# Trunk layer with gated convolution, pooling and Fourier branches, then feed-forward

A Trainium2 kernel in Tile, and a series of changes to it. Each change is traced through the code, then its result is given.

The kernel keeps activations transposed, eight tiles of 128 channels by 1280 tokens, and splits the fp32 operands of its large products into a high and a low F32R part, so that each such product is three matmuls accumulated in PSUM. `Weights` streams weight units through small rings of raw, high and low tiles, while the activations live in tags of the `big` pool with fixed slot counts: 16 for "R", 8 for "F", 2 for "q" and 3 for "s". In the Fourier branch the generators `position_dft` and `channel_dft` are advanced by hand inside a block where PE, DVE, Activation and Pool keep the order of the code. `gate_mult` multiplies each result `y` by its gate in place, and `gate_add` adds it to `M[m]`, which is then split for the output projection. Data dependences and slot releases are turned into waits automatically, so when every slot of its tag is held, a tile's first write waits until an earlier tile of its tag has had its last reader.

## The inputs

The reference program's inputs, by name, type and shape:

~~~text
x_prompt: float32 [1, 256, 1024]
x_sample: float32 [1, 1024, 1024]
p_prompt: float32 [1, 1, 256, 256]
p_sample: float32 [1, 1, 1024, 256]
norm_mix_g: float32 [1, 1024]
w_in: float32 [1, 1024, 7168]
b_gate: float32 [1, 3072]
pool_w: float32 [1, 4, 256, 256]
pool_scale: float32 [1, 1024]
conv_w: float32 [1, 31, 1024]
conv_b: float32 [1, 1024]
conv_ln_g: float32 [1, 1024]
conv_ln_b: float32 [1, 1024]
conv_out_w: float32 [1, 1024, 1024]
fnet_w: float32 [1, 4, 256, 256]
w_o: float32 [1, 1024, 1024]
norm_ff_g: float32 [1, 1024]
w_ff1: float32 [1, 1024, 4096]
w_ff2: float32 [1, 4096, 1024]
norm_ple_g: float32 [1, 1024]
w_ple_gate: float32 [1, 1024, 1024]
w_ple_proj: float32 [1, 256, 1024]
final_norm_g: float32 [1024]
~~~

## The kernel

This version passes the check below. Parts that the changes do not touch are left out, as marked.

~~~python
from collections import deque
import numpy as np
import concourse.bass as bass
import concourse.tile as tile
from concourse import mybir
F32 = mybir.dt.float32
F32R = mybir.dt.float32r
AF = mybir.ActivationFunctionType
ALU = mybir.AluOpType
P = 128
KT = 8
S = 1024
R = 256
T = S + R
SLOT = 1288
WIDE = 1328
GAP = 15
TAPS = 31
CW = S + GAP + R
NB = ((0, 512), (512, 512), (1024, 256))
EW, OW = 642, 638
EPS = 1e-6
V_GMIX, V_GFF, V_GPLE, V_GFIN, V_BG, V_PS, V_CB, V_LG, V_LB, V_CWT = 0, 8, 16, 24, 32, 56, 64, 72, 80, 88
NV = V_CWT + KT * TAPS
NEDGE = 4 * 40
NCONST = NV + P + 10 + 1 + 4 + NEDGE
class Weights:
    def __init__(self, nc, pool, units):
        self.nc, self.pool, self.units = nc, pool, units
        self.raw, self.split = {}, {}
        self.loaded = self.prepared = self.at = 0
    def load(self, upto, parts=1):
        todo = []
        while self.loaded < min(upto, len(self.units)):
            i = self.loaded
            if self.units[i][1] is not None:
                self.raw[i] = self.pool.tile([P, 1024], F32, tag="wr", bufs=2, name=f"wr{i}")
# ... lines 38 to 46 left out
    def load_into(self, tiles):
        for t in tiles:
            self.nc.sync.dma_start(out=t[:, :1024], in_=self.units[self.loaded][1])
            self.raw[self.loaded] = t[:, :1024]
            self.loaded += 1
    def prepare_parts(self, parts):
        raw = self.raw.pop(self.prepared)
        hi, lo = self.operands()
        for c in range(0, 1024, 1024 // parts):
            cols = slice(c, c + 1024 // parts)
            self.nc.vector.tensor_copy(out=hi[:, cols], in_=raw[:, cols])
            self.nc.vector.tensor_tensor(out=lo[:, cols], in0=raw[:, cols], in1=hi[:, cols].bitcast(F32),
                                         op=ALU.subtract)
            yield
    def operands(self):
        i = self.prepared
        self.prepared += 1
        self.split[i] = tuple(self.pool.tile([P, 1024], F32R, tag=t, bufs=3, name=f"{t}{i}") for t in ("wh", "wl"))
        return self.split[i]
    def prepare(self, upto):
        nc = self.nc
        while self.prepared < min(upto, len(self.units)):
            i = self.prepared
            self.load(i + 1)
            raw = self.raw.pop(i)
            eng = self.units[i][0]
            hi, lo = self.operands()
            if eng in "dq":
                nc.vector.tensor_copy(out=hi, in_=raw)
            else:
                nc.scalar.activation(out=hi, in_=raw, func=AF.Copy)
            (nc.gpsimd if eng in "pq" else nc.vector).tensor_tensor(
                out=lo, in0=raw, in1=hi[:, :].bitcast(F32), op=ALU.subtract)
    def next(self, ahead=2, loads=3):
        i = self.at
        self.at += 1
        self.prepare(i + 1 + ahead)
        self.load(i + loads + ahead)
        return self.split.pop(i)
def trunk_tile(tc, nc, a):
    from contextlib import ExitStack
    with ExitStack() as ctx:
        _trunk(ctx, tc, nc, a)
def _trunk(ctx, tc, nc, a):
    cp = ctx.enter_context(tc.tile_pool(name="const", bufs=1))
    wp = ctx.enter_context(tc.tile_pool(name="wts", bufs=2))
    bp = ctx.enter_context(tc.tile_pool(name="big", bufs=1))
    dp = ctx.enter_context(tc.tile_pool(name="spill", bufs=1, space=bass.MemoryType.DRAM))
    pm = ctx.enter_context(tc.tile_pool(name="pm", bufs=2, space=bass.MemoryType.PSUM))
    pq = ctx.enter_context(tc.tile_pool(name="pq", bufs=2, space=bass.MemoryType.PSUM))
    ctx.enter_context(tc.manual_schedule(engines={mybir.EngineType.SP}))
    dve, act, pe, pool, sp = nc.vector, nc.scalar, nc.tensor, nc.gpsimd, nc.sync
    BUFS = dict(R=16, F=8, v=2, c=2, q=2, s=3)
    count = [0]
    def slot(tag, dt=F32, name="x"):
        count[0] += 1
        cols = WIDE if tag in "vc" else SLOT
        return bp.tile([P, cols], dt, tag=tag, bufs=BUFS[tag], name=f"{name}{count[0]}")
    def spill(cols, name):
        count[0] += 1
        return dp.tile([P, cols], F32, tag=f"{name}{count[0]}", name=f"d_{name}{count[0]}")
    def mm_psum():
        count[0] += 1
        return pm.tile([P, 1536], F32, tag="mm", name=f"mm{count[0]}")
    def sm_psum():
        count[0] += 1
        return pq.tile([P, 512], F32, tag="sm", name=f"sm{count[0]}")
    def f32(ap):
        return ap.bitcast(F32)
    cst = cp.tile([P, NCONST], F32, name="cst")
# ... lines 117 to 126 left out
    mean_col = cp.tile([P, 1], F32, name="mean_col")
    dve.memset(mean_col, 1.0 / 1024.0)
    def vec(base, i):
        return cst[:, base + i:base + i + 1]
    bg = deque()
    def pump(budget):
        while bg and budget > 0:
            try:
                budget -= next(bg[0])
            except StopIteration:
                bg.popleft()
    def drain():
        pump(1e9)
    def passes(ps, w, x, wc, xo, blocks, first, last, between=None):
        (wh, wl), (xh, xl) = w, x
        for n, (ww, xx) in enumerate(((wh, xh), (wh, xl), (wl, xh))):
            for po, xb, size in blocks:
                ins = pe.matmul(ps[:, po:po + size], ww[:, wc:wc + P], xx[:, xo + xb:xo + xb + size],
                                start=first and n == 0, stop=last and n == 2)
                if between:
                    next(between, None)
        return ins
    TB = tuple((b, b, n) for b, n in NB)
    def mtile(ps, w, xs, wcs, blocks=TB, xo=0, first=True, last=True):
        for j, (x, wc) in enumerate(zip(xs, wcs)):
            passes(ps, w, x, wc, xo, blocks, first and j == 0, last and j == len(xs) - 1)
    def split(src, tag, name, cols=T, lo_tag=None, eng=dve):
        hi = slot(tag, dt=F32R, name=name + "h")
        lo = slot(lo_tag or tag, dt=F32R, name=name + "l")
        act.activation(out=hi[:, :cols], in_=src[:, :cols], func=AF.Copy)
        eng.tensor_tensor(out=lo[:, :cols], in0=src[:, :cols], in1=f32(hi[:, :cols]), op=ALU.subtract)
        return hi, lo
    def token_rsqrt(ss, lo=0, hi=T):
        n = (hi - lo) // P
        pc = sm_psum()
        for _ in token_sums(pc, ss, lo, hi):
            pass
        return rsqrt_of(pc, n)
    def token_sums(pc, ss, lo=0, hi=T):
        for j in range((hi - lo) // P):
            pe.matmul(pc[:, j:j + 1], ss[:, lo + j * P:lo + (j + 1) * P], ones_col, start=True, stop=True)
            yield
    def rsqrt_of(pc, n):
        count[0] += 1
        c = cp.tile([P, 10], F32, tag="cmp", bufs=2, name=f"cmp{count[0]}")
        r = cp.tile([P, 10], F32, tag="cmr", bufs=2, name=f"cmr{count[0]}")
        dve.tensor_scalar(out=c[:, :n], in0=pc[:, :n], scalar1=1.0 / 1024.0, scalar2=EPS,
                          op0=ALU.mult, op1=ALU.add)
        pool.tensor_tensor(out=r[:, :n], in0=c[:, :n], in1=mhalf[:, :n], op=ALU.pow)
        return r
    def token_rows(r, dst, lo=0, hi=T, by_dma=True):
        n = (hi - lo) // P
        if by_dma:
            ps = sm_psum()
            pe.matmul(ps[:n, :P], r[:, :n], ident, start=True, stop=True)
            count[0] += 1
            rt = cp.tile([10, P], F32, tag="cmt", bufs=1, name=f"cmt{count[0]}")
            act.activation(out=rt[:n, :], in_=ps[:n, :P], func=AF.Copy)
            d = dp.tile([1, T], F32, tag=f"rt{count[0]}", name=f"d_rt{count[0]}")
            sp.dma_start(out=d[:, lo:hi].rearrange("o (j p) -> (o j) p", p=P), in_=rt[:n, :])
            sp.dma_start(out=dst[:, lo:hi], in_=d[:, lo:hi].to_broadcast([P, hi - lo]))
            return
        for j0 in range(0, n, 4):
            ps = sm_psum()
            m = min(4, n - j0)
            for j in range(m):
                pe.matmul(ps[:, j * P:(j + 1) * P], r[:, j0 + j:j0 + j + 1].to_broadcast([P, P]), ident,
                          start=True, stop=True)
            act.activation(out=dst[:, lo + j0 * P:lo + (j0 + m) * P], in_=ps[:, :m * P], func=AF.Copy)
    def stat_steps(ss, dst, k0, k1):
        r = []
        return {k0: lambda: r.append(token_rsqrt(ss)), k1: lambda: token_rows(r[0], dst)}
    w_in = a["w_in"]
    folded = [spill(1024, "wf") for _ in range(8)]
    pool_in = [spill(2048, "wp") for _ in range(3)]
    w_fold = a["w_fold"]
    units = [("d", a["w_proj"][0]), ("d", a["w_proj"][1]), ("d", a["w_fnet"][0]), ("d", w_fold[0]), ("d", w_fold[1])]
    units += [("d", a["w_fnet"][1])] + [("p", w_fold[i]) for i in range(2, 6)] + [("q", w_fold[i]) for i in (6, 7)]
    units += [(None, None)] * 2
    units += [("p", pool_in[g][:, n * 1024:(n + 1) * 1024]) for g in (2, 1, 0) for n in (1, 0)]
    units += [("a", w_in[24]), ("a", w_in[25])]
    units += [("a", folded[g]) for g in range(4)]
    units += [("a", a["w_sp"])]
    units += [("a", folded[4 + g]) for g in range(4)]
    for i in range(8):
        units += [("p", w_in[8 + i]), ("p", w_in[i])]
        if i < 7:
            units += [("p", w_in[26 + 2 * i]), ("p", w_in[27 + 2 * i])]
    units += [("p", w_in[40 + i]) for i in range(8)]
    units += [("d", a["w_conv"][i]) for i in range(8)]
    units += [("d", a["w_o"][i]) for i in range(8)]
    for j in range(8):
        units += [("d", a["w_ff1"][4 * j + i]) for i in range(4)]
        units += [("d", a["w_ff2"][4 * j + i]) for i in range(4)]
    units += [("q", a["w_gate"][i]) for i in range(8)] + [("p", a["w_gate"][i]) for i in range(5)]
    def row_tile(name):
        count[0] += 1
        return cp.tile([P, T], F32, tag="rb", bufs=1, name=f"{name}_{count[0]}")
    W = Weights(nc, wp, units)
    K8 = [k * P for k in range(KT)]
    def pool_raw(b, tag):
        t = slot(tag, name="wpr")
        sp.dma_start(out=t[:, :1024], in_=a["w_pool"][b])
        return t
    PARTS = (slice(0, 512), slice(512, T)), (slice(0, T),)
    pt = []
# ... lines 233 to 242 left out
    F = []
    for k in range(KT):
        t = slot("F", name="xT")
        sp.dma_start(out=t[:, :T], in_=a["xT"][k])
# ... lines 247 to 252 left out
    ph, mw_t, mw_d, X = [], [], [], []
    ss = slot("c", name="ss")
    def square(k):
        if k == 0:
            act.activation(out=ss[:, :T], in_=F[k][:, :T], func=AF.Square)
        else:
            sq = slot("v", name="sq")
            if k == 1:
                pool.tensor_tensor(out=sq[:, :T], in0=F[k][:, :T], in1=F[k][:, :T], op=ALU.mult)
            else:
                act.activation(out=sq[:, :T], in_=F[k][:, :T], func=AF.Square)
            dve.tensor_tensor(out=ss[:, :T], in0=ss[:, :T], in1=sq[:, :T], op=ALU.add)
    def proj(ps, w, i, k, between=None):
        passes(ps, w, ph[k], k * 512 + (i % 4) * P, 0, TB, k == 0, k == 1, between)
    prj = {}
    def proj_out(i, ps):
        st = slot("R" if i < 5 else "s", name="prj")
        act.activation(out=st[:, :T], in_=ps[:, :T], func=AF.Copy)
        prj[i] = st
    def proj_spill(i):
        sp.dma_start(out=proj_d[:, i * T:(i + 1) * T], in_=prj.pop(i)[:, :T])
# ... lines 274 to 286 left out
    def channel_map_out(g, pm_, ps_):
        t = slot("cv"[g % 2], dt=F32R, name="mw")
        for src, h, l, n in ((pm_[:, :512], t[:, :512], t[:, 512:1024], 512),
                             (ps_[:4], mid[0][:4, g * 256:(g + 1) * 256], mid[1][:4, g * 256:(g + 1) * 256], 256)):
            act.activation(out=h, in_=src, func=AF.Copy)
            dve.tensor_tensor(out=l, in0=src, in1=f32(h), op=ALU.subtract)
        mw_t.append(t)
    def xn_scale(k):
        dve.scalar_tensor_tensor(out=F[k][:, :T], in0=F[k][:, :T], scalar=vec(V_GMIX, k), in1=rb,
                                 op0=ALU.mult, op1=ALU.mult)
    def pool_slots():
        return slot("R", dt=F32R, name="wph"), slot("R", dt=F32R, name="wpl")
    def pool_split(raw, hi, lo):
        dve.tensor_copy(out=hi[:, :1024], in_=raw[:, :1024])
        dve.tensor_tensor(out=lo[:, :1024], in0=raw[:, :1024], in1=f32(hi[:, :1024]), op=ALU.subtract)
    first_u = []
    def fold_step(g, h, eng=act):
        w, m = W.next(0, 1), wp[g // 2]
        ps = mm_psum()
        b = (g % 2) * 512
# ... lines 307 to 324 left out
        out = st[:, :1024].rearrange("p (n k j) -> p n k j", n=2, k=4)
        if eng is dve:
            dve.tensor_copy(out=out, in_=src)
        else:
# ... lines 329 to 331 left out
    def map_step(g, w):
        return g, *channel_map(g, w, sm_psum(), sm_psum()[:, :256])
    xnh = []
    def xn_hi(k):
        hi = slot("R", dt=F32R, name="xnh")
        xnh.append(hi)
        return act.activation(out=hi[:, :T], in_=F[k][:, :T], func=AF.Copy)
    def xn_lo(k, eng=dve):
        lo = slot("R", dt=F32R, name="xnl")
        ins = eng.tensor_tensor(out=lo[:, :T], in0=F[k][:, :T], in1=f32(xnh[k][:, :T]), op=ALU.subtract)
        X.append((xnh[k], lo))
        return ins
    E = mybir.EngineType
    with tc.manual_schedule(engines={E.PE, E.DVE, E.Activation, E.Pool}):
        steps = W.prepare_parts(2)
        for k in range(2):
            hi, lo = slot("R", dt=F32R, name="ph"), slot("R", dt=F32R, name="pl")
            next(steps)
            for cols in PARTS[k]:
                act.activation(out=hi[:, cols], in_=pt[k][:, cols], func=AF.Copy)
                dve.tensor_tensor(out=lo[:, cols], in0=pt[k][:, cols], in1=f32(hi[:, cols]), op=ALU.subtract)
            ph.append((hi, lo))
        for _ in steps:
            pass
        ct = slot("R", dt=F32R, name="ct")
        raws = [slot("R", name="wr") for _ in range(2)]
        wp = [pool_slots(), None]
        W.prepare(2)
        w = W.next(0, 1)
        pss = [mm_psum(), mm_psum()]
        turns = [(j, n) for j in range(3) for n in range(2)]
        for k, blocks, order in ((0, TB[:1], turns), (0, TB[1:], turns), (1, TB, sorted(turns, key=lambda jn: jn[1]))):
            (wh, wl), (xh, xl) = w, ph[k]
            for j, n in order:
                ww, xx = ((wh, xh), (wl, xh), (wh, xl))[j]
                wc = k * 512 + n * P
                for po, xb, size in blocks:
                    pe.matmul(pss[n][:, po:po + size], ww[:, wc:wc + P], xx[:, xb:xb + size],
                              start=k == 0 and j == 0, stop=k == 1 and j == 2)
        square(0)
        square(1)
        proj_out(0, pss[0])
        square(2)
        pool.dma_start(out=ct[:, :1156], in_=a["dft"][4][:, :1156])
        proj_out(1, pss[1])
        square(3)
        W.load_into(raws)
        def proj_tile(i):
            ps = mm_psum()
            proj(ps, w, i, 0)
            proj(ps, w, i, 1)
            return ps
        proj_out(2, proj_tile(2))
        square(4)
        square(5)
        proj_out(3, proj_tile(3))
        w = W.next(0, 0)
        ps = proj_tile(4)
        square(6)
        square(7)
        proj_out(4, ps)
# ... lines 393 to 399 left out
        pc = sm_psum()
        sums = token_sums(pc, ss)
        ps = mm_psum()
        proj(ps, w, 6, 0)
# ... lines 404 to 411 left out
        proj_out(7, ps)
        token_rows(r, rb)
        W.prepare(5)
        proj_spill(6)
        proj_spill(7)
        W.load_into([slot("R", name="wr") for _ in range(2)])
        mid = [slot("q", dt=F32R, name="mid") for _ in range(2)]
        wf = W.next(0, 1)
        channel_map_out(*map_step(0, wf))
        fold_step(0, 0)
# ... lines 422 to 429 left out
        xn_scale(0)
        wf = W.next(0, 1)
        channel_map_out(*map_step(2, wf))
        xn_hi(0)
# ... lines 434 to 462 left out
        xn_scale(6)
        xn_lo(5, pool)
        xn_hi(6)
        xn_lo(6)
# ... lines 467 to 469 left out
        for t in mw_t:
            mw_d.append(spill(1024, "mw"))
            sp.dma_start(out=mw_d[-1], in_=f32(t[:, :1024]))
        wu = [W.next(0, 3), W.next(0, 3)]
        pss_u = [mm_psum(), mm_psum()]
        for k in range(10):
            for n in range(2):
                j = k - 2 * n
                if 0 <= j < KT:
                    passes(pss_u[n], wu[n], X[j], K8[j], 0, TB, j == 0, j == KT - 1)
    msp_d = dp.tile([16, 1024], F32, tag="msp", name="d_msp")
    for n, t in enumerate((mid[0], mid[1], mid[0], mid[0])):
        act.dma_start(out=msp_d[4 * n:4 * n + 4, :], in_=f32(t[:4, :1024]))
    def fold(k):
# ... lines 484 to 500 left out
        yield .67
    pooled_d = [None] * 8
    def pooled(i, u):
        win = 1 + i // 2
# ... lines 505 to 526 left out
        yield 1.8
    def pair(xs, blocks=TB, between=()):
        between = dict(between)
        ws = [W.next(), W.next(1)]
# ... lines 531 to 541 left out
    def single():
        w = W.next()
        ps = mm_psum()
        for j in range(KT):
            ins = passes(ps, w, X[j], K8[j], 0, TB, j == 0, j == KT - 1)
            if j in inside:
                with tc.issue_after(ins.ins):
                    inside.pop(j)()
        return ps
    def up_evac(i, ps):
        u = slot("v", name="up")
        for c0, c1 in ((0, 8), (1032, 1040), (1296, 1304)):
            pool.memset(u[:, c0:c1], 0.0)
        act.activation(out=u[:, 8:1032], in_=ps[:, :S], func=AF.Copy)
        act.activation(out=u[:, 1040:1296], in_=ps[:, S:T], func=AF.Copy)
        return u
    gate_d = []
    def gate(i):
        ps = single()
        st = slot("s", name="gt")
        act.activation(out=st[:, :T], in_=ps[:, :T], func=AF.Sigmoid, bias=vec(V_BG, i))
        d = spill(T, "gate")
        act.dma_start(out=d, in_=st[:, :T])
        gate_d.append(d)
    Z = []
    def zsplit(k):
        Z.append(split(F[k], "svcqFFFF"[k], "z", lo_tag="svcqFFFs"[k]))
        yield 1.4
    def fold_weights(g):
        p, m = slot("s", name="wf"), slot("s", name="wf")
        act.dma_start(out=p[:, :1024], in_=w_in[16 + 2 * g])
        act.dma_start(out=m[:, :1024], in_=w_in[17 + 2 * g])
        t = row_tile("wf")
        dve.tensor_tensor(out=t[:, :1024], in0=p[:, :1024], in1=m[:, :1024], op=ALU.add)
        yield 1.14
        dve.tensor_tensor(out=m[:, :1024], in0=p[:, :1024], in1=m[:, :1024], op=ALU.subtract)
        act.dma_start(out=folded[g], in_=t[:, :1024])
        act.dma_start(out=folded[4 + g], in_=m[:, :1024])
        yield 1.14
# ... lines 581 to 601 left out
    EB = ((0, 0, 322), (512, 322, 320))
    OB = ((0, 0, 320), (512, 320, 318))
    u_d = {}
    def u_evac(key, ps, blocks, cols):
# ... lines 606 to 610 left out
        if key == ("e", "sp"):
            d = dp.tile([16, EW], F32, tag="usp", name="d_usp")
# ... lines 613 to 638 left out
    C = [None] * 8
# ... lines 640 to 667 left out
    def swish_splits():
        while free and waiting:
            SW.append(split(C[waiting.popleft()], "R", "sw"))
            yield 1.4
    def layernorm():
        t = lsum[0]
        mu = slot("v", name="mu")
        def mean():
            for b, n in NB:
                ps = sm_psum()
                pe.matmul(ps[:, :n], mean_col.to_broadcast([P, P]), t[:, b:b + n], start=True, stop=True)
                act.activation(out=mu[:, b:b + n], in_=ps[:, :n], func=AF.Copy)
# ... lines 680 to 708 left out
    for i in range(8):
# ... lines 710 to 715 left out
        for c0 in (0, GAP + S, GAP + S + GAP + R):
            pool.memset(v[:, c0:c0 + GAP], 0.0)
        dve.tensor_tensor(out=v[:, GAP:GAP + S], in0=pa[:, :S], in1=sg[:, :S], op=ALU.mult)
        dve.tensor_tensor(out=v[:, 2 * GAP + S:2 * GAP + T], in0=pa[:, S:T], in1=sg[:, S:T], op=ALU.mult)
# ... lines 720 to 725 left out
    for i in range(16, 24):
        gate(i)
        if i == 23:
            free.append(True)
            bg.appendleft(swish_splits())
        pump(13.5)
    drain()
    def reload(d, tag="s", name="rl", cols=T, dt=F32):
        t = slot(tag, dt=dt, name=name)
        (pool if dt == F32R else sp).dma_start(out=t[:, :cols], in_=d)
        return t
    X = SW
    M = [None] * 8
    D = [None] * 4
    def dft_load(i, tag):
        D[i] = slot(tag, dt=F32R, name="dft")
        pool.dma_start(out=D[i], in_=a["dft"][i])
    def contribute(m, gt, product):
        if M[m] is None:
            M[m] = slot("F", name="m")
            product(M[m])
        else:
            product(gt)
            dve.tensor_tensor(out=M[m][:, :T], in0=M[m][:, :T], in1=gt[:, :T], op=ALU.add)
    def conv_out(m, ps, gt):
        contribute(m, gt, lambda d: dve.tensor_tensor(
            out=d[:, :T], in0=ps[:, :T], in1=gt[:, :T], op=ALU.mult))
    def pool_out(m, r, gt):
        contribute(m, gt, lambda d: dve.scalar_tensor_tensor(
            out=d[:, :T], in0=r[:, :T], scalar=vec(V_PS, m), in1=gt[:, :T], op0=ALU.mult, op1=ALU.mult))
    MW, UP = {}, {}
    def m_load(g):
        t = MW[g] = slot("v", dt=F32R, name="mw")
        pool.dma_start(out=t[:, :1024], in_=mw_d[g])
        pool.dma_start(out=t[:16, 1024:1280], in_=msp_d[:, g * 256:(g + 1) * 256])
    def u_load(par, g):
        UP[(par, g)] = reload(u_d[(par, g)], "c", "u" + par, 2 * (EW if par == "e" else OW), F32R)
    def usp_load():
        nonlocal usp
        usp = slot("R", dt=F32R, name="usp")
        pool.dma_start(out=usp[:16, :EW], in_=u_d[("e", "sp")])
    usp = None
    PAIRS = ((("e", 0), ("e", 128)), (("e", 256), ("e", 384)), (("e", 512), ("o", 0)),
             (("o", 127), ("o", 254)), (("o", 382), ("o", 510)))
    def channel_dft(g, loc):
        ue, uo = UP[("e", g)], UP.pop(("o", g))
        mw = MW[g]
        for j, pair in enumerate(PAIRS):
            ps = sm_psum()
            t = slot("R", dt=F32R, name="pp")
            for q, (par, c0) in enumerate(pair):
# ... lines 777 to 781 left out
                if par == "e":
                    pe.matmul(out, usp[:16, c0:c0 + P], mw[:16, 1024:1280], start=False, stop=True)
                loc[(par, c0)] = ((t, q * 256), (t, 512 + q * 256))
            act.activation(out=t[:, :512], in_=ps[:, :512], func=AF.Copy)
# ... lines 786 to 791 left out
    def last_tokens(g, loc, ps):
        ue, mw = UP.pop(("e", g)), MW.pop(g)
        for ct in range(2):
# ... lines 795 to 798 left out
            pe.matmul(out, mw[:16, 1024 + ct * P:1024 + (ct + 1) * P], usp[:16, EW - 2:EW],
                      start=False, stop=True)
        if g < 3:
            u_load("e", g + 1)
        count[0] += 1
        last = loc["last"] = cp.tile([P, 8], F32, tag="last", bufs=2, name=f"last{count[0]}")
        if g == 0:
            last_evac(last, ps)
    def last_evac(last, ps):
        for ct in range(2):
            dve.tensor_tensor(
                out=last[:, 4 * ct:4 * ct + 4].rearrange("p (i s) -> p i s", i=2),
                in0=ps[:, 2 * ct:2 * ct + 2, None].to_broadcast([P, 2, 2]), in1=last_scale, op=ALU.mult)
    ungated, gated = deque(), deque()
    def gate_mult(eng):
        m, y, gt = ungated.popleft()
        eng.tensor_tensor(out=y[:, :T], in0=y[:, :T], in1=gt[:, :T], op=ALU.mult)
        gated.append((m, y))
    def gate_add():
        m, y = gated.popleft()
        dve.tensor_tensor(out=M[m][:, :T], in0=M[m][:, :T], in1=y[:, :T], op=ALU.add)
    def position_dft(m, loc):
        g, ct = divmod(m, 2)
        gt = reload(gate_d[16 + m])
        ps = mm_psum()
        def tab(i, o0, n):
            return D[i][:, o0:o0 + n], D[i + 1][:, o0:o0 + n]
        def terms(out, *ts):
            for j, (key, (hi, lo)) in enumerate(ts):
                (th, oh), (tl, ol) = loc[g][key]
                for n, (t, off, c) in enumerate(((th, oh, hi), (tl, ol, hi), (th, oh, lo))):
                    pe.matmul(out, t[:, off + ct * P:off + (ct + 1) * P], c,
                              start=j == 0 and n == 0, stop=j == len(ts) - 1 and n == 2)
        terms(ps[:, 0:258], (("e", 0), tab(0, 0, 258)), (("e", 128), tab(0, 258, 258)))
        yield
        terms(ps[:, 1024:1280], (("e", 256), tab(2, 0, 256)), (("e", 384), tab(2, 256, 256)))
        yield
        if ct == 1 and g < 3:
            last_tokens(g + 1, loc[g + 1], ps[:, 260:264])
            yield
        terms(ps[:, 512:768], (("o", 127), tab(0, 516, 256)), (("o", 254), tab(0, 772, 256)))
        yield
        terms(ps[:, 768:1024], (("o", 382), tab(2, 512, 256)), (("o", 510), tab(2, 768, 256)))
        yield
        terms(ps[:, 1280:1536], (("e", 512), tab(2, 1024, 256)), (("o", 0), tab(0, 1028, 256)))
        yield
        be, bo = bs[:, 512 * ct:512 * ct + 256], bs[:, 512 * ct + 256:512 * ct + 512]
        act.activation(out=bs[:, 512 * ct:512 * ct + 512], in_=ps[:, 512:1024], func=AF.Copy)
        y = slot("R" if m == 6 else "q", name="y")
        if ct == 1 and g < 3:
            last_evac(loc[g + 1]["last"], ps[:, 260:264])
        add = [loc[g]["last"][:, 4 * ct + n:4 * ct + n + 1] for n in range(4)]
        for e in range(2):
            dve.scalar_tensor_tensor(out=y[:, 2 * e:512:4], in0=ps[:, e:256:2], scalar=add[e],
                                     in1=be[:, e::2], op0=ALU.add, op1=ALU.subtract)
            dve.scalar_tensor_tensor(out=y[:, 1020 + 2 * e:512:-4], in0=ps[:, 2 - e:256:2], scalar=add[e],
                                     in1=be[:, 2 - e::2], op0=ALU.add, op1=ALU.add)
        dve.tensor_tensor(out=y[:, 1:512:2], in0=ps[:, 1024:1280], in1=bo, op=ALU.subtract)
        dve.tensor_tensor(out=y[:, 1023:512:-2], in0=ps[:, 1024:1280], in1=bo, op=ALU.add)
        yield
        act.activation(out=y[:, 512:513], in_=ps[:, 256:257], func=AF.Identity, bias=add[0])
        for e in range(2):
            act.activation(out=y[:, S + e:T:2], in_=ps[:, 1280 + e:1536:2], func=AF.Identity, bias=add[2 + e])
        ungated.append((m, y, gt))
        yield
    steps = [("conv", 0), ("conv", 1)] + [("pool", 0), ("pool", 1)]
    steps += [s for m in range(2, 5) for s in (("conv", m), ("pool", 2 * m - 2), ("pool", 2 * m - 1))]
    steps += [("conv", m) for m in range(5, 8)]
    def step_load(kind, m):
        if kind == "conv":
            return reload(gate_d[8 + m], "s", "gt")
        return reload(pooled_d[m], "vc"[m % 2], "pl"), reload(gate_d[m], "q", "gt")
    loc = [{} for _ in range(4)]
    ahead = deque(step_load(*s) for s in steps[:2])
    for n, (kind, m) in enumerate(steps):
        if n + 2 < len(steps):
            ahead.append(step_load(*steps[n + 2]))
        now = ahead.popleft()
        if kind == "pool":
            pool_out(m, *now)
            continue
# ... lines 880 to 884 left out
        if m == 7:
            first = channel_dft(0, loc[0])
            inside.update({0: lambda: (usp_load(), dft_load(0, "R")),
                           1: lambda: dft_load(1, "R"),
                           2: lambda: (dft_load(2, "R"), dft_load(3, "R"))})
            inside.update({k: lambda: next(first) for k in range(4, KT)})
        if m == 0:
            pss = pair(X)
        ps = pss[m] if m < 2 else single()
        if m < 7:
            conv_out(m, ps, now)
    X = []
    bs = row_tile("bs")
    with tc.manual_schedule(engines={E.PE, E.DVE, E.Activation, E.Pool}):
        for _ in first:
            pass
        dve.tensor_tensor(out=now[:, :T], in0=ps[:, :T], in1=now[:, :T], op=ALU.mult)
        gated.append((7, now))
        for g in range(3):
            if g < 2:
                m_load(g + 2)
            pos = [position_dft(2 * g + ct, loc) for ct in range(2)]
            chan = channel_dft(g + 1, loc[g + 1])
            for c in "0000C00C1C011C+1C111":
                if c == "+":
                    gate_mult(pool)
                    gate_add()
                else:
                    next(chan if c == "C" else pos[int(c)])
            for _ in chan:
                pass
            if g == 2:
                X += [split(M[k], "R", "mg", eng=(dve, pool)[k]) for k in range(2)]
            next(pos[1])
            gate_mult(pool)
            if g < 2:
                gate_add()
        pos = [position_dft(6 + ct, loc) for ct in range(2)]
        for _ in range(6):
            next(pos[0])
        X += [split(M[2], "R", "mg")]
        gate_add()
        next(pos[0])
        gate_mult(pool)
        for _ in range(6):
            next(pos[1])
        X += [split(M[3], "R", "mg")]
        gate_add()
        next(pos[1])
        gate_mult(pool)
        for k in range(4, KT):
            if k > 5:
                gate_add()
            X.append(split(M[k], "R", "mg"))
    H = [None] * 8
    ss = None
    def square_sum(i, ss, h, lo=0, hi=T, tag="v", sq_tag="q"):
        if ss is None:
            ss = slot(tag, name="hss")
            act.activation(out=ss[:, lo:hi], in_=h[:, lo:hi], func=AF.Square)
        else:
            sq = slot(sq_tag, name="hsq")
            act.activation(out=sq[:, lo:hi], in_=h[:, lo:hi], func=AF.Square)
            dve.tensor_tensor(out=ss[:, lo:hi], in0=ss[:, lo:hi], in1=sq[:, lo:hi], op=ALU.add)
        return ss
    def scaled_split(h, g, name):
        hi = slot("R", dt=F32R, name=name + "h")
        lo = slot("R", dt=F32R, name=name + "l")
        act.activation(out=hi[:, :T], in_=h[:, :T], func=AF.Copy, scale=g)
        dve.scalar_tensor_tensor(out=lo[:, :T], in0=h[:, :T], scalar=g, in1=f32(hi[:, :T]),
                                 op0=ALU.mult, op1=ALU.subtract)
        return hi, lo
    def h_evac(i, ps):
        nonlocal ss
        x = reload(a["xT"][i])
        H[i] = slot("F", name="h")
        dve.tensor_tensor(out=H[i][:, :T], in0=ps[:, :T], in1=x[:, :T], op=ALU.add)
        ss = square_sum(i, ss, H[i])
    for i, ps in enumerate(pair(X)):
        h_evac(i, ps)
    for i in range(2, 8):
        h_evac(i, single())
    X = [scaled_split(H[k], vec(V_GFF, k), "hn") for k in range(KT)]
    rb = row_tile("rb")
    stat = stat_steps(ss, rb, 2, 4)
    ss = None
    XP = []
    for j in range(8):
# ... lines 973 to 987 left out
        for q in range(4):
            w = W.next()
            pss2 = [mm_psum(), mm_psum()]
            for ks in ((0, 1), (2, 3)) if q == 0 else ((0, 1, 2, 3),):
# ... lines 992 to 994 left out
            for n in range(2):
                h = H[2 * q + n]
                dve.tensor_tensor(out=h[:, :T], in0=h[:, :T], in1=pss2[n][:, :T], op=ALU.add)
                if j == 7:
                    XP.append(scaled_split(h, vec(V_GPLE, 2 * q + n), "hp"))
                    ss = square_sum(2 * q + n, ss, h, tag="s", sq_tag="R" if q < 3 else "q")
    rb2 = slot("v", name="rb2")
    stat = stat_steps(ss, rb2, 2, 4)
    kept = {}
    fs = None
    def first_gate(i, ps, pj):
        nonlocal fs
        t = slot("s", name="pg")
        for po, xo, m in TB[:2]:
            dve.tensor_tensor(out=t[:, xo:xo + m], in0=ps[:, po:po + m], in1=rb2[:, xo:xo + m], op=ALU.mult)
        act.activation(out=t[:, :S], in_=t[:, :S], func=AF.Sigmoid)
# ... lines 1011 to 1016 left out
        yield
        if fs is None:
            fs = sq
        else:
            dve.tensor_tensor(out=fs[:, :S], in0=fs[:, :S], in1=sq[:, :S], op=ALU.add)
    pss = pair(XP, TB[:2], stat)
    for i in range(8):
        pj = slot("s", name="pj")
# ... lines 1025 to 1027 left out
        else:
            w = W.next() if i < 7 else W.next(0, 4)
            if i > 4:
                kept[i] = w
            ps = mm_psum()
            mtile(ps, w, XP, K8, TB[:2])
        steps = first_gate(i, ps, pj)
        if i < 7:
            for _ in steps:
                pass
        if i == 3:
            pj2 = [slot("c", name="pj") for _ in range(2)]
# ... lines 1040 to 1042 left out
    with tc.manual_schedule(engines={E.PE, E.DVE, E.Activation, E.Pool}):
        next(steps)
        wk = slot("v", name="wk")
        tk = slot("s", name="tk")
        order = (7, 6, 5, 0, 1, 2, 3, 4)
        fs2 = wk[:, :R]
        pss = {}
        def quarter(t, n):
            return t[:, (n % 4) * R:(n % 4 + 1) * R]
        def gate_a(n):
            t = quarter(tk, n)
            dve.tensor_tensor(out=t, in0=pss[n][:, :R], in1=rb2[:, S:T], op=ALU.mult)
            act.activation(out=t, in_=t, func=AF.Sigmoid)
        def gate_b(n):
            i = order[n]
            t = quarter(tk, n)
            h = H[i][:, S:T]
            dve.tensor_tensor(out=t, in0=t, in1=quarter(pj2[i // 4], i), op=ALU.mult)
            dve.tensor_tensor(out=h, in0=h, in1=t, op=ALU.add)
        def gate_c(n, eng, between=lambda: None):
            i = order[n]
            h = H[i][:, S:T]
            sq = wk[:, (1 + n % 4) * R:(2 + n % 4) * R] if n else fs2
            act.activation(out=sq, in_=h, func=AF.Square)
            between()
            if n:
                eng.tensor_tensor(out=fs2, in0=fs2, in1=sq, op=ALU.add)
            act.activation(out=quarter(hy[i // 4], i), in_=h, func=AF.Copy, scale=vec(V_GFIN, i))
        def out_first(i, eng):
            y = H[i][:, :S]
            if eng is dve:
                dve.scalar_tensor_tensor(out=y, in0=y, scalar=vec(V_GFIN, i), in1=rb[:, :S],
                                         op0=ALU.mult, op1=ALU.mult)
            else:
                eng.tensor_tensor(out=y, in0=y, in1=rb[:, :S], op=ALU.mult)
            sp.dma_start(out=a["yT"][i][:, :S], in_=y)
        by_dve = {4: (0, 1), 5: (2,), 6: (3,)}
        by_pool = {4: (4,), 7: (5,)}
        base = W.at
        for n, i in enumerate(order):
            w = kept[i] if i in kept else W.next(0, 1)
            if n == 3:
                r = token_rsqrt(fs, 0, S)
                W.prepare(base + 3)
            if n == 4:
                hy = [slot("q", name="hy") for _ in range(2)]
                token_rows(r, rb, 0, S, by_dma=False)
            pss[n] = mm_psum()
            mtile(pss[n], w, XP, K8, ((0, S, R),))
# ... lines 1092 to 1126 left out
def _round12(x):
    m, e = np.frexp(x.astype(np.float32).astype(np.float64))
    return np.ldexp(np.round(m * 4096.0) / 4096.0, e).astype(np.float32)
# ... lines 1130 to 1133 left out
    def put(i, o, v):
        t[i, :, o:o + v.shape[1]] = v
# ... lines 1136 to 1171 left out
        def factor(size, t):
            cnt = min(t + h - 1, size - 1) - max(t - h, 0) + 1
            return win / cnt
# ... lines 1175 to 1182 left out
    def unit(w, m):
        return w.reshape(KT, P, m, P).transpose(2, 1, 0, 3).reshape(m, P, KT * P)
# ... lines 1185 to 1208 left out
    def cols_of(v, n):
        return v.reshape(n, P).T
# ... lines 1211 to 1220 left out
def kernel(**inputs):
    import concourse.bacc as bacc
    from concourse.bass_utils import run_bass_kernel_spmd
    arrays = _layout({k: np.asarray(v) for k, v in inputs.items()})
    nc = bacc.Bacc("TRN2", target_bir_lowering=False, num_devices=1)
    aps = {k: nc.dram_tensor(f"in_{k}", v.shape, F32, kind="ExternalInput").ap() for k, v in arrays.items()}
    aps["yT"] = nc.dram_tensor("out_yT", (KT, P, T), F32, kind="ExternalOutput").ap()
    with tile.TileContext(nc) as tc:
        trunk_tile(tc, nc, aps)
    res = run_bass_kernel_spmd(nc, [{f"in_{k}": v for k, v in arrays.items()}], core_ids=[0])
    y = res.results[0]["out_yT"].reshape(1024, T)
    return (np.ascontiguousarray(y[:, S:].T).reshape(1, R, 1024), np.ascontiguousarray(y[:, :S].T).reshape(1, S, 1024))
~~~

## The check

Each version is built for the chip and then run in the instruction-level simulator with its race detector on. The run must end, and the outputs must be finite and agree with the reference within bounds. A version can fail by a data race (a PSUM bank conflict among them), a semaphore race, a deadlock, NaN or inf, wrong values, a read of memory that it has not written, or a refusal by the build. The simulator fills memory that was never written with NaN and refuses most reads of bytes that still belong to an earlier tile. Tile gives a tile its slot at its first write; tiles of one tag take their slots in the order in which the code first writes them, while other ready work may be reordered; a deadlock over slots is found when the kernel is built.

## Change 1, to the kernel above

~~~diff
--- before.py
+++ after.py
@@ -932,10 +932,10 @@
         gate_add()
         next(pos[1])
         gate_mult(pool)
-        for k in range(4, KT):
-            if k > 5:
-                gate_add()
-            X.append(split(M[k], "R", "mg"))
+    X += [split(M[k], "R", "mg") for k in range(4, 6)]
+    gate_add()
+    gate_add()
+    X += [split(M[k], "R", "mg") for k in range(6, KT)]
     H = [None] * 8
     ss = None
     def square_sum(i, ss, h, lo=0, hi=T, tag="v", sq_tag="q"):
~~~

The splits of `M[4]` to `M[7]` leave the block that schedules PE, DVE, Activation and Pool manually, and both remaining `gate_add` calls now precede the splits of `M[6]` and `M[7]`. Two things are to be checked: whether `M[6]` and `M[7]` each hold their last gated term before being split, and whether every "R" slot these splits need is released by work that does not wait on them.

`gated` receives nine entries in order: `(7, now)`, then m 0 to m 7. The `g` loop makes two `gate_add` calls for `g` 0, two for `g` 1 and one for `g` 2; one more follows each of the splits of `M[2]` and `M[3]`. Those seven pops end with m 5, so `M[4]` and `M[5]` are complete before their splits. The two remaining calls pop m 6 and m 7. Each writes the `M` tile that a later split reads, and that tracked dependence holds even where other work is reordered.

Tag "R" has 16 slots. The splits of `M[0]` to `M[3]` hold 8 and `y` for m 6 holds 1. The four `D` tables and the five tiles of `loc[3]` are last read by matmuls for m 7, placed earlier on PE. `M[4]` and `M[5]` bring the count to 13. The first `gate_add` writes an "F" tile already owned, needs no "R" slot and releases `y`, leaving 12. `M[6]` and `M[7]` take 4 more, which makes exactly 16.

Verdict: it passes the check.

Result: the version passed the check.

## Change 2, to the kernel above

This one passes the check and is taken as given; a later change starts from it.

~~~diff
--- before.py
+++ after.py
@@ -201,8 +201,7 @@
     pool_in = [spill(2048, "wp") for _ in range(3)]
     w_fold = a["w_fold"]
     units = [("d", a["w_proj"][0]), ("d", a["w_proj"][1]), ("d", a["w_fnet"][0]), ("d", w_fold[0]), ("d", w_fold[1])]
-    units += [("d", a["w_fnet"][1])] + [("p", w_fold[i]) for i in range(2, 6)] + [("q", w_fold[i]) for i in (6, 7)]
-    units += [(None, None)] * 2
+    units += [("d", a["w_fnet"][1])] + [("p", w_fold[i]) for i in range(2, 6)] + [("q", w_fold[6]), ("q", w_fold[7])] + [(None, None)] * 2
     units += [("p", pool_in[g][:, n * 1024:(n + 1) * 1024]) for g in (2, 1, 0) for n in (1, 0)]
     units += [("a", w_in[24]), ("a", w_in[25])]
     units += [("a", folded[g]) for g in range(4)]
~~~

## Change 3, on top of change 1

~~~diff
--- before.py
+++ after.py
@@ -193,6 +193,8 @@
                 pe.matmul(ps[:, j * P:(j + 1) * P], r[:, j0 + j:j0 + j + 1].to_broadcast([P, P]), ident,
                           start=True, stop=True)
             act.activation(out=dst[:, lo + j0 * P:lo + (j0 + m) * P], in_=ps[:, :m * P], func=AF.Copy)
+    def token_stat(ss, dst, by_dma=True):
+        token_rows(token_rsqrt(ss), dst, by_dma=by_dma)
     def stat_steps(ss, dst, k0, k1):
         r = []
         return {k0: lambda: r.append(token_rsqrt(ss)), k1: lambda: token_rows(r[0], dst)}
@@ -201,8 +203,7 @@
     pool_in = [spill(2048, "wp") for _ in range(3)]
     w_fold = a["w_fold"]
     units = [("d", a["w_proj"][0]), ("d", a["w_proj"][1]), ("d", a["w_fnet"][0]), ("d", w_fold[0]), ("d", w_fold[1])]
-    units += [("d", a["w_fnet"][1])] + [("p", w_fold[i]) for i in range(2, 6)] + [("q", w_fold[i]) for i in (6, 7)]
-    units += [(None, None)] * 2
+    units += [("d", a["w_fnet"][1])] + [("p", w_fold[i]) for i in range(2, 6)] + [("q", w_fold[6]), ("q", w_fold[7])] + [(None, None)] * 2
     units += [("p", pool_in[g][:, n * 1024:(n + 1) * 1024]) for g in (2, 1, 0) for n in (1, 0)]
     units += [("a", w_in[24]), ("a", w_in[25])]
     units += [("a", folded[g]) for g in range(4)]
@@ -359,9 +360,11 @@
         W.prepare(2)
         w = W.next(0, 1)
         pss = [mm_psum(), mm_psum()]
-        turns = [(j, n) for j in range(3) for n in range(2)]
-        for k, blocks, order in ((0, TB[:1], turns), (0, TB[1:], turns), (1, TB, sorted(turns, key=lambda jn: jn[1]))):
+        for k, blocks, inner in ((0, TB[:1], 1), (0, TB[1:], 1), (1, TB, 0)):
             (wh, wl), (xh, xl) = w, ph[k]
+            order = [(j, n) for j in range(3) for n in range(2)]
+            if not inner:
+                order.sort(key=lambda jn: jn[1])
             for j, n in order:
                 ww, xx = ((wh, xh), (wl, xh), (wh, xl))[j]
                 wc = k * 512 + n * P
@@ -844,7 +847,7 @@
         yield
         be, bo = bs[:, 512 * ct:512 * ct + 256], bs[:, 512 * ct + 256:512 * ct + 512]
         act.activation(out=bs[:, 512 * ct:512 * ct + 512], in_=ps[:, 512:1024], func=AF.Copy)
-        y = slot("R" if m == 6 else "q", name="y")
+        y = slot("s" if m == 7 else "q", name="y")
         if ct == 1 and g < 3:
             last_evac(loc[g + 1]["last"], ps[:, 260:264])
         add = [loc[g]["last"][:, 4 * ct + n:4 * ct + n + 1] for n in range(4)]
@@ -923,12 +926,12 @@
         for _ in range(6):
             next(pos[0])
         X += [split(M[2], "R", "mg")]
-        gate_add()
         next(pos[0])
         gate_mult(pool)
         for _ in range(6):
             next(pos[1])
         X += [split(M[3], "R", "mg")]
+        gate_add()
         gate_add()
         next(pos[1])
         gate_mult(pool)
~~~

It adds an uncalled `token_stat`, rewrites `units` and the first matmul order, places `y` in "s" for m 7 and "q" otherwise, and delays one `gate_add` past the `M[3]` split. Two things are to be checked: whether each `order` keeps its `start` and `stop` matmuls first and last, and whether a "q" slot is released ahead of the first write of `y` for m 6 in DVE order.

With `inner` 1, `order` runs `j` 0, 1, 2 with both `n` for each; with `inner` 0 the stable sort groups by `n` and `j` still rises. For each `n` and block, `start=k == 0 and j == 0` meets the first matmul and `stop=k == 1 and j == 2` the last. Blocks begin at columns 0, 512 and 1024, and the Trainium skill ("PSUM — Partial Sum Buffer") gives a bank 512 fp32 values, so no start clears another block. This place holds.

Tag "q" has 2 slots. In `g` 2, `y` for m 4 takes one; the "+" step adds m 3, freeing the slot that `y` for m 5 takes. `if g < 2:` skips the closing `gate_add`. Six `next(pos[0])` calls then put the first `scalar_tensor_tensor` into `y` for m 6 on DVE: 2 slots held, 0 free. The adds for m 4 and m 5 both stand behind the split of `M[3]`, later on DVE. The write waits for an add, and the adds wait behind the write.

Verdict: it deadlocks.

Result: the version deadlocked.

~~~text
DeadlockException: Deadlock detected!
Tile wh80_7635 (needed by I-7637, InstTensorCopy from kernel.py::75) is waiting for a slot of tag 'wh' of pool 'wts' (bufs=3); all of that tag's slots are held by wh77_6611, wh78_6692, wh79_7470.
Tile y514_7385 (needed by I-7386, InstTensorScalarPtr from kernel.py::855) is waiting for a slot of tag 'q' of pool 'big' (bufs=2); all of that tag's slots are held by y495_7232, y507_7330.
Tile mm530_7476 (needed by I-7478, InstMatmult from kernel.py::144) is waiting for a slot of tag 'mm' of pool 'pm' (bufs=2); all of that tag's slots are held by mm513_7353, mm518_7402.
If the tiles on a line above must be live at the same time, raise bufs= for their tag or give some of them another tag.
  line 1231, in kernel: with tile.TileContext(nc) as tc:
~~~

## Change 4, on top of change 2

~~~diff
--- before.py
+++ after.py
@@ -193,6 +193,8 @@
                 pe.matmul(ps[:, j * P:(j + 1) * P], r[:, j0 + j:j0 + j + 1].to_broadcast([P, P]), ident,
                           start=True, stop=True)
             act.activation(out=dst[:, lo + j0 * P:lo + (j0 + m) * P], in_=ps[:, :m * P], func=AF.Copy)
+    def token_stat(ss, dst, by_dma=True):
+        token_rows(token_rsqrt(ss), dst, by_dma=by_dma)
     def stat_steps(ss, dst, k0, k1):
         r = []
         return {k0: lambda: r.append(token_rsqrt(ss)), k1: lambda: token_rows(r[0], dst)}
@@ -843,7 +845,7 @@
         yield
         be, bo = bs[:, 512 * ct:512 * ct + 256], bs[:, 512 * ct + 256:512 * ct + 512]
         act.activation(out=bs[:, 512 * ct:512 * ct + 512], in_=ps[:, 512:1024], func=AF.Copy)
-        y = slot("R" if m == 6 else "q", name="y")
+        y = slot("s" if m == 7 else "q", name="y")
         if ct == 1 and g < 3:
             last_evac(loc[g + 1]["last"], ps[:, 260:264])
         add = [loc[g]["last"][:, 4 * ct + n:4 * ct + n + 1] for n in range(4)]
~~~

It adds a helper `token_stat` that nothing shown calls, and in `position_dft` moves `y` for m 6 from tag "R" to "q" and for m 7 from "q" to "s". Two things are to be checked: whether the `gate_add` that frees a "q" slot precedes the first write of `y` for m 6 on DVE, and whether the three "s" slots hold `y` for m 7 beside the `gt` reloads.

In `g` 2, `y` for m 4 and `y` for m 5 occupy both "q" slots, since `BUFS` gives "q" 2. The `gate_add` of the "+" step there pops m 3, and the call under `if g < 2:` is skipped, so `gated` leaves the loop holding m 4 and m 5. Next come six `next(pos[0])` calls; the sixth issues the first `scalar_tensor_tensor` into `y` for m 6, which now needs a "q" slot. The `gate_add()` for m 4 is printed after `X += [split(M[2], "R", "mg")]`, and the one for m 5 after the split of `M[3]`.

DVE keeps code order inside this block. The write of `y` waits for a slot, the slot waits for the add of m 4, and that add is queued behind the write, so nothing more on DVE in this block moves.

In "s", `gt` for m 6 is last read by a `gate_mult(pool)` ahead of the six `next(pos[1])` calls, so `gt` and `y` for m 7 fill 2 of 3 slots. That place holds by count, but it lies behind the stopped write.

Verdict: it deadlocks.

Result: the version deadlocked.

~~~text
DeadlockException: Deadlock detected!
Tile wh80_7635 (needed by I-7637, InstTensorCopy from kernel.py::75) is waiting for a slot of tag 'wh' of pool 'wts' (bufs=3); all of that tag's slots are held by wh77_6611, wh78_6692, wh79_7470.
Tile y514_7385 (needed by I-7386, InstTensorScalarPtr from kernel.py::853) is waiting for a slot of tag 'q' of pool 'big' (bufs=2); all of that tag's slots are held by y495_7232, y507_7330.
Tile mm530_7476 (needed by I-7478, InstMatmult from kernel.py::144) is waiting for a slot of tag 'mm' of pool 'pm' (bufs=2); all of that tag's slots are held by mm513_7353, mm518_7403.
If the tiles on a line above must be live at the same time, raise bufs= for their tag or give some of them another tag.
  line 1229, in kernel: with tile.TileContext(nc) as tc:
~~~

## Change 5, to the kernel above

~~~diff
--- before.py
+++ after.py
@@ -193,6 +193,8 @@
                 pe.matmul(ps[:, j * P:(j + 1) * P], r[:, j0 + j:j0 + j + 1].to_broadcast([P, P]), ident,
                           start=True, stop=True)
             act.activation(out=dst[:, lo + j0 * P:lo + (j0 + m) * P], in_=ps[:, :m * P], func=AF.Copy)
+    def token_stat(ss, dst, by_dma=True):
+        token_rows(token_rsqrt(ss), dst, by_dma=by_dma)
     def stat_steps(ss, dst, k0, k1):
         r = []
         return {k0: lambda: r.append(token_rsqrt(ss)), k1: lambda: token_rows(r[0], dst)}
@@ -844,7 +846,7 @@
         yield
         be, bo = bs[:, 512 * ct:512 * ct + 256], bs[:, 512 * ct + 256:512 * ct + 512]
         act.activation(out=bs[:, 512 * ct:512 * ct + 512], in_=ps[:, 512:1024], func=AF.Copy)
-        y = slot("R" if m == 6 else "q", name="y")
+        y = slot("s" if m == 7 else "q", name="y")
         if ct == 1 and g < 3:
             last_evac(loc[g + 1]["last"], ps[:, 260:264])
         add = [loc[g]["last"][:, 4 * ct + n:4 * ct + n + 1] for n in range(4)]
@@ -913,29 +915,24 @@
                     next(chan if c == "C" else pos[int(c)])
             for _ in chan:
                 pass
-            if g == 2:
-                X += [split(M[k], "R", "mg", eng=(dve, pool)[k]) for k in range(2)]
-            next(pos[1])
-            gate_mult(pool)
+            for _ in pos[1]:
+                pass
             if g < 2:
-                gate_add()
+                gate_mult(pool)
+            gate_add()
         pos = [position_dft(6 + ct, loc) for ct in range(2)]
-        for _ in range(6):
-            next(pos[0])
+        X += [split(M[k], "R", "mg", eng=(pool, dve)[k]) for k in range(2)]
+        gate_mult(pool)
+        for _ in pos[0]:
+            pass
         X += [split(M[2], "R", "mg")]
-        gate_add()
-        next(pos[0])
-        gate_mult(pool)
-        for _ in range(6):
-            next(pos[1])
-        X += [split(M[3], "R", "mg")]
-        gate_add()
-        next(pos[1])
-        gate_mult(pool)
-        for k in range(4, KT):
-            if k > 5:
-                gate_add()
-            X.append(split(M[k], "R", "mg"))
+        for _ in pos[1]:
+            pass
+        gate_mult(dve)
+        gate_mult(dve)
+        while gated:
+            gate_add()
+    X += [split(M[k], "R", "mg") for k in range(3, KT)]
     H = [None] * 8
     ss = None
     def square_sum(i, ss, h, lo=0, hi=T, tag="v", sq_tag="q"):
~~~

It adds an uncalled `token_stat`, retags `y` for m 6 and 7, reorders the `gate_mult`, `gate_add` and split calls, and moves the splits from `M[3]` on past the manual schedule. Two things are to be checked: whether every `M[k]` has received all its gated terms before its split, and whether a "q" slot is released before `y` for m 6 is first written.

The `gate_add` calls pop `gated` in this order: `(7, now)` and m 0 in `g` 0, m 1 and m 2 in `g` 1, m 3 and m 4 in `g` 2. `M[0]`, `M[1]` and `M[2]` are split after those. `gated` then holds m 5, two `gate_mult(dve)` calls append m 6 and m 7, and `while gated:` adds all three before `split(M[k], "R", "mg") for k in range(3, KT)`. Every term precedes its split.

At the end of `g` 2, `y` for m 4 and m 5 hold both "q" slots. The now unconditional `gate_add()` reads m 4's `y` last, ahead on DVE of the write of `y` for m 6, so one slot is free.

In "s", `gt` for m 5 is released by the `gate_mult(pool)` after the first two splits, leaving `gt` for m 6, `gt` for m 7 and `y` for m 7: 3 of 3. Inside the block "R" peaks at 15 of 16, as with 4 `D`, 5 `loc[3]` and 6 split tiles; the later splits make exactly 16 once the matmuls for m 7 have released the other 9.

Verdict: it passes the check.

Result: the version passed the check.

## Change 6, to the kernel above

~~~diff
--- before.py
+++ after.py
@@ -844,7 +844,7 @@
         yield
         be, bo = bs[:, 512 * ct:512 * ct + 256], bs[:, 512 * ct + 256:512 * ct + 512]
         act.activation(out=bs[:, 512 * ct:512 * ct + 512], in_=ps[:, 512:1024], func=AF.Copy)
-        y = slot("R" if m == 6 else "q", name="y")
+        y = slot("s" if m == 7 else "q", name="y")
         if ct == 1 and g < 3:
             last_evac(loc[g + 1]["last"], ps[:, 260:264])
         add = [loc[g]["last"][:, 4 * ct + n:4 * ct + n + 1] for n in range(4)]
~~~

In `position_dft`, the tile `y` takes tag "s" for m 7 and "q" for every other m, where it took "R" for m 6 and "q" otherwise. Two things are to be checked: whether the three "s" slots can hold `y` for m 7 beside the `gt` reloads, and whether a "q" slot is freed by a `gate_add` that precedes the first write of `y` for m 6 on DVE.

Tag "s" has 3 slots. `gt` for m 5 is last read by the `gate_mult(pool)` that closes `g` 2, and `gt` for m 6 by the one ahead of the six `next(pos[1])` calls. Those six calls load `gt` for m 7 and write its `y`, which makes 2 tiles live. The "s" count suffices.

Tag "q" has 2 slots. In `g` 2, `y` for m 4 takes one, the "+" step's `gate_add` pops m 3, and `y` for m 5 takes the slot so freed. With `if g < 2:` false, no further add follows. The sixth `next(pos[0])` for m 6 issues `scalar_tensor_tensor` into its `y`, which finds 2 slots held and none free. The add that releases m 4's slot is printed after the split of `M[2]`, behind that write on DVE.

The block keeps DVE in code order, and the Trainium skill ("PSUM — Partial Sum Buffer") states that VectorE's queue is strict FIFO. The write waits for the add's release, the add waits behind the write, and the slots form a closed circle.

Verdict: it deadlocks.

Result: the version deadlocked.

~~~text
DeadlockException: Deadlock detected!
Tile wh80_7635 (needed by I-7637, InstTensorCopy from kernel.py::75) is waiting for a slot of tag 'wh' of pool 'wts' (bufs=3); all of that tag's slots are held by wh77_6611, wh78_6692, wh79_7470.
Tile y514_7385 (needed by I-7386, InstTensorScalarPtr from kernel.py::852) is waiting for a slot of tag 'q' of pool 'big' (bufs=2); all of that tag's slots are held by y495_7232, y507_7330.
Tile mm530_7476 (needed by I-7478, InstMatmult from kernel.py::144) is waiting for a slot of tag 'mm' of pool 'pm' (bufs=2); all of that tag's slots are held by mm513_7353, mm518_7403.
If the tiles on a line above must be live at the same time, raise bufs= for their tag or give some of them another tag.
  line 1228, in kernel: with tile.TileContext(nc) as tc:
~~~
